# A change to a kernel

A Trainium2 kernel in Tile for eight cores. Each change is traced through the code before it is run; then its result is given, and at the end why.

## The inputs

From the reference program:

~~~python
D_MODEL = 1024
BATCH = 1
SEQ = 512
DEPTH = 1
HEAD_DIM = 64
DSA_HEADS = 8
DSA_LATENT = 128
IDX_HEADS = 8
IDX_DIM = 32
DSA_TOPK_MAX = 256
NSA_HEADS = 8
NSA_KV_HEADS = 2
NSA_GROUP = NSA_HEADS // NSA_KV_HEADS
CMP_LEN = 32
CMP_STRIDE = 16
CMP_HIDDEN = 128
SLC_LEN = 64
SLC_TOPN = 16
WINDOW = 512
FORCE_BONUS = 1e6
Q_BLOCK = 128
D_FF = 4 * D_MODEL
RMS_EPS = 1e-6
NEG_INF = -1e30
WIDTH_A = DSA_HEADS * HEAD_DIM
WIDTH_B = NSA_HEADS * HEAD_DIM
NSA_KV_W = NSA_KV_HEADS * HEAD_DIM
COL_SIZES = (WIDTH_A, DSA_LATENT, IDX_HEADS * IDX_DIM, IDX_DIM, IDX_HEADS,
             WIDTH_B, 6 * NSA_KV_W, 3 * NSA_HEADS, 2 * D_MODEL)
D_IN = WIDTH_A + DSA_LATENT + IDX_HEADS * IDX_DIM + IDX_DIM + IDX_HEADS + WIDTH_B + 6 * NSA_KV_W + 3 * NSA_HEADS + 2 * D_MODEL
kernel_name = "hybrid_dsa_nsa_gated_block"
_drawn_inputs = setup_float32
def setup_float32(seed: int = 0) -> dict:
    key = jax.random.key(0)
    ks = jax.random.split(key, 24)
    f32 = jnp.float32
    L, dh = DEPTH, HEAD_DIM
    def nrm(k, shape, scale):
        return jax.random.normal(k, shape, f32) * scale
    def gain(k, n):
        return 1.0 + 0.05 * jax.random.normal(k, (DEPTH, n), f32)
    return {
        "x": nrm(ks[0], (BATCH, SEQ, D_MODEL), 1.0),
        "g_mix": gain(ks[1], D_MODEL),
        "w_in": nrm(ks[2], (L, D_MODEL, D_IN), D_MODEL ** -0.5),
        "g_q_a": gain(ks[3], dh),
        "g_k_a": gain(ks[4], dh),
        "g_lat_a": gain(ks[5], DSA_LATENT),
        "w_uk_a": nrm(ks[6], (L, DSA_LATENT, dh), DSA_LATENT ** -0.5),
        "w_uv_a": nrm(ks[7], (L, DSA_LATENT, dh), DSA_LATENT ** -0.5),
        "g_q_b": gain(ks[8], dh),
        "g_kc_b": gain(ks[9], dh),
        "g_ks_b": gain(ks[10], dh),
        "g_kw_b": gain(ks[11], dh),
        "pe_cmp_b": nrm(ks[12], (L, CMP_LEN, dh), 0.1),
        "phi_k1_b": nrm(ks[13], (L, CMP_LEN * dh, CMP_HIDDEN), (CMP_LEN * dh) ** -0.5),
        "phi_k2_b": nrm(ks[14], (L, CMP_HIDDEN, dh), CMP_HIDDEN ** -0.5),
        "phi_v1_b": nrm(ks[15], (L, CMP_LEN * dh, CMP_HIDDEN), (CMP_LEN * dh) ** -0.5),
        "phi_v2_b": nrm(ks[16], (L, CMP_HIDDEN, dh), CMP_HIDDEN ** -0.5),
        "w_up_a": nrm(ks[17], (L, WIDTH_A, D_MODEL), WIDTH_A ** -0.5),
        "w_up_b": nrm(ks[18], (L, WIDTH_B, D_MODEL), WIDTH_B ** -0.5),
        "w_out": nrm(ks[19], (L, D_MODEL, D_MODEL), D_MODEL ** -0.5),
        "g_mlp": gain(ks[20], D_MODEL),
        "w_ff1": nrm(ks[21], (L, D_MODEL, D_FF), D_MODEL ** -0.5),
        "w_ff2": nrm(ks[22], (L, D_FF, D_MODEL), D_FF ** -0.5),
    }
def setup_float32(seed=0):
    import zlib
    import numpy as np
    out = dict(_drawn_inputs(seed))
    spreads = {}
    factors = {'g_q_a': 5.941,
     'g_k_a': 7.701,
     'g_lat_a': 3.301,
     'g_q_b': 8.0,
     'g_kc_b': 23.464,
     'g_ks_b': 8.0,
     'g_kw_b': 8.0,
     'pe_cmp_b': 3.113}
    for name, (base, spread) in spreads.items():
        noise = np.random.default_rng([zlib.crc32(name.encode()), seed]).standard_normal(out[name].shape)
        drawn = base * np.exp(spread * noise) if base else spread * noise
        out[name] = __import__('jax').numpy.asarray(drawn.astype(out[name].dtype))
    for name, factor in factors.items():
        out[name] = (out[name] * factor).astype(out[name].dtype)
    return out
def setup_inputs():
    return {k: jnp.asarray(v).astype(jnp.bfloat16) for k, v in setup_float32(0).items()}
~~~

## The kernel

This version passes the check below. Parts that the changes do not touch are left out, as marked.

~~~python
import numpy as np
import ml_dtypes
from contextlib import ExitStack
from concourse import mybir
import concourse.bass as bass
BF = mybir.dt.bfloat16
F16 = mybir.dt.float16
F32 = mybir.dt.float32
ACT = mybir.ActivationFunctionType
ALU = mybir.AluOpType
AX = mybir.AxisListType
NEG = -1e30
EPS = 1e-6
G8 = [list(range(8))]
C8 = ("core_a", "core_b", "hbm")
SYNC = mybir.DependencyInfo(mybir.DependencyClass.Sync, mybir.DependencyReason.DATA)
def input_shard_spec():
    return {
        "w_ff1": (None, None, C8),
        "w_ff2": (None, C8, None),
    }
def _tables():
# ... lines 23 to 31 left out
    U = np.zeros((128, 2, 8, 16))
# ... lines 33 to 54 left out
def kernel(tc, ins, outs):
    nc = tc.nc
    V, A, T, SP, PL = nc.vector, nc.scalar, nc.tensor, nc.sync, nc.gpsimd
# ... lines 58 to 65 left out
    vb_dram = nc.dram_tensor("vb_all", [64, 8, 256], F16)
    va_dram = nc.dram_tensor("va_all", [64, 8, 128], F16)
    with ExitStack() as es:
        P = es.enter_context(tc.sbuf_pool(name="sb", bufs=1))
        W2 = es.enter_context(tc.sbuf_pool(name="w2", bufs=5))
        psA = es.enter_context(tc.psum_pool(name="psA", bufs=2))
        psS = es.enter_context(tc.psum_pool(name="psS", bufs=3))
        psT = es.enter_context(tc.psum_pool(name="psT", bufs=2))
        psO = es.enter_context(tc.psum_pool(name="psO", bufs=1))
        def bank(pool, shape):
            n = int(np.prod(shape[1:]))
            t = pool.tile([128, 512], F32, tag="b", name="ps")
            ap = t[0:shape[0], 0:n]
            if len(shape) == 3:
                ap = ap.rearrange("p (a b) -> p a b", a=shape[1])
            elif len(shape) == 4:
                ap = ap.rearrange("p (a b c) -> p a b c", a=shape[1], b=shape[2])
            return ap
        es2 = ExitStack()
        pe_ = es2.enter_context(tc.sbuf_pool(name="early", bufs=1))
        early = {"xo", "junk", "widx", "wk4", "wkv", "wqb", "hT32", "dg", "kI", "acc"}
        WE = es2.enter_context(tc.sbuf_pool(name="we", bufs=2))
        def sb(name, shape, dt=BF, pool=None):
            return (pool or (pe_ if name in early else P)).tile(shape, dt, name=name)
# ... lines 90 to 92 left out
        A.dma_start(out=ident_t[:], in_=id_d[:, :])
        gm = sb("gm", [16, 128])
        A.dma_start(out=gm[0:8, :], in_=ins["g_mix"].rearrange("o (k p) -> (o k) p", p=128))
        A.dma_start(out=gm[8:16, :], in_=ins["g_mlp"].rearrange("o (k p) -> (o k) p", p=128))
# ... lines 97 to 110 left out
        def load(out, in_, after=None, small=False):
            d = SP.dma_start(out=out, in_=in_)
            if small:
                return
            n = 3 if es2 is not None and "loop" not in keep else 2
            if len(bulk) >= n:
                tc.add_manual_dep(d.ins, bulk[-n].ins.name, SYNC, reason="throttle")
            if after is not None:
                tc.add_manual_dep(d.ins, after.ins.name, SYNC, reason="order")
            bulk.append(d)
# ... lines 121 to 132 left out
        def loads2(after):
# ... lines 134 to 142 left out
            for kv, nm in enumerate("kv"):
                src = ins["phi_%s1_b" % nm][0].rearrange("(l r d) h -> r d l h", l=4, r=8)[bass.ds(pid, 1)].rearrange("o d l h -> (o d) l h")
                load(w1[:, kv], src, small=True)
            load(wc[:], wsrc[:, :, 512:640])
            SP.dma_start(out=wukv[:, 0], in_=ins["w_uk_a"][0])
# ... lines 148 to 152 left out
        def loads3(after):
            load(wgm[:], wsrc[:, :, bass.ds(pid * 256 + 2240, 256)], after)
            srcb = ins["w_up_b"][0].rearrange("(s q d) c -> s d q c", s=2, q=4, d=64)
            for s in range(2):
                load(wup[64 * s:64 * s + 64, 1], srcb[s])
            srca = ins["w_up_a"][0].rearrange("(q p) c -> p q c", q=4)
            for q in range(0, 4, 2):
                load(wup[:, 0, q:q + 2], srca[:, q:q + 2])
# ... lines 161 to 164 left out
        U = cbf[:, 280:536].rearrange("p (m c) -> p m c", m=2)
# ... lines 166 to 177 left out
        KT = sb("KT", [128, 8, 2, 64], F16)
# ... lines 179 to 181 left out
        gall = sb("gall", [128, 8, 2, 64], F16)
        xall = [sb("xall%d" % i, [128, 8, 8, n]) for i, n in enumerate((8, 24, 32))]
        xres = [sb("xres%d" % i, [128, 8, 32], F32) for i in range(2)]
        r2all = sb("r2all", [128, 8, 64], F32)
# ... lines 186 to 188 left out
        yall1 = [sb("yall1%d" % i, [n, 1, 8, 128]) for i, n in enumerate((128, 64, 64))]
        cc = es.enter_context(tc.collective(
            replica_groups=G8,
            shared_outs=[kIall[:], KT[:], zall[:], hall[:], gall[:], xall[0][:], xall[1][:], xall[2][:], xres[0][:], xres[1][:], r2all[:],
                         fall[0][:], fall[1][:], fall1[0][:], fall1[1][:], fall1[2][:], yall[0][:], yall[1][:], yall1[0][:], yall1[1][:], yall1[2][:], vb_dram[:, :, :], va_dram[:, :, :], KTa[:]],
            sems=25))
        sems = iter(cc.sems)
        def gather(dst, src, pat, rearr=False):
            s = next(sems)
            kw = {"rearrange" if rearr else "repeat": pat}
            inc = cc.remote_dma_broadcast_einops(dst, src, remote_sem=s, **kw)
            cc.wait_inc(s, inc, acquire=[dst])
        A2A = "R p S f -> S p R f"
        es.enter_context(tc.manual_schedule())
        nc.scalar.preload_act_table_set("natural_log_exp_and_others")
        epst = sb("epst", [128, 1], F32)
# ... lines 205 to 218 left out
        T.matmul(gps, lhsT=gm[:], rhs=ident[0:16, 0:16], start=True, stop=True)
# ... lines 220 to 226 left out
        V.tensor_tensor(out=Sf, in0=identf[:, 0:64], in1=identf[:, 64:128], op=ALU.add)
        junk = sb("junk", [64, 1024])
        ss = sb("ss", [64, 1], F32)
        A.activation(out=junk[:], in_=xo[:], func=ACT.Square, accum_out=ss[:])
        gT = sb("gT", [128, 16], F32)
        V.tensor_copy(gT[:], gps)
        hT32 = sb("hT32", [128, 8, 64], F32)
        V.tensor_tensor(out=hT32[:], in0=xps, in1=gT[:, 0:8].unsqueeze(2).to_broadcast([128, 8, 64]), op=ALU.mult)
        rr = sb("rr", [64, 1], F32)
        A.activation(out=rr[:], in_=ss[:], func=ACT.Ln, scale=1.0 / 1024, bias=epst[0:64, :])
        A.activation(out=rr[:], in_=rr[:], func=ACT.Exp, scale=-0.5)
        hhi = sb("hhi", [128, 8, 64])
        A.copy(hhi[:], hT32[:])
        dg = sb("dg", [64, 64], F32)
        V.tensor_scalar(out=dg[:], in0=ident[0:64, 0:64], scalar1=rr[:], scalar2=None, op0=ALU.mult)
        wk4 = sb("wk4", [128, 8, 4, 32])
        V.tensor_copy(wk4[:], widx[:, :, 256:288].unsqueeze(2).to_broadcast([128, 8, 4, 32]))
        rps = bank(psA, [128, 64])
        T.matmul(rps, lhsT=onesf[0:64, :], rhs=dg[:], start=True, stop=True)
        R = sb("R", [128, 64], F32)
        hlo = sb("hlo", [128, 8, 64])
        V.tensor_tensor(out=hlo[:], in0=hT32[:], in1=hhi[:], op=ALU.subtract)
# ... lines 249 to 251 left out
        def proj(out, lhs, hs=None):
            hs = hs or (hhi, hlo)
            n = 8 * len(hs)
            i = 0
            for h in hs:
                for k in range(8):
                    T.matmul(out, lhsT=lhs(k), rhs=h[:, k, :], start=(i == 0), stop=(i == n - 1))
                    i += 1
        def proj_tok(out, rhs, hs):
            n = 8 * len(hs)
            i = 0
            for h in hs:
                for k in range(8):
                    T.matmul(out, lhsT=h[:, k, :], rhs=rhs(k), start=(i == 0), stop=(i == n - 1))
                    i += 1
        def rstd(out, ps):
            A.activation(out=out, in_=ps, func=ACT.Ln, bias=epst[:])
            A.activation(out=out, in_=out, func=ACT.Exp, scale=-0.5)
        def sigm(out, e, in_, scale):
            A.activation(out=e, in_=in_, func=ACT.Exp, scale=-scale)
            PL.tensor_scalar(out=e, in0=e, scalar1=1e18, scalar2=None, op0=ALU.min)
            A.activation(out=e, in_=e, func=ACT.Ln, bias=onet[0:e.shape[0], :])
            A.activation(out=out, in_=e, func=ACT.Exp, scale=-1.0)
        kps = bank(psA, [128, 64])
        proj(kps, lambda k: wk4[:, k].rearrange("p a b -> p (a b)"))
        Rb2 = R[:].unsqueeze(1).to_broadcast([128, 2, 64])
        Rb4 = R[:].unsqueeze(1).to_broadcast([128, 4, 64])
        kI = sb("kI", [128, 64], F32)
        V.tensor_tensor(out=kI[:], in0=kps, in1=R[:], op=ALU.mult)
# ... lines 281 to 285 left out
        def warm(n, rhs):
            wb = bank(psT, [128, 512])
            for _ in range(n):
                T.matmul(wb, lhsT=ident, rhs=rhs, start=True, stop=True)
# ... lines 290 to 310 left out
        for pr in range(4):
# ... lines 312 to 323 left out
            rl = WE.tile([128, 512], F32, tag="rl", name="rl")
            for lo, hi in ((0, 512),) if pr < 3 else ((0, 256), (256, 512)):
                A.activation(out=rl[:, lo:hi], in_=lps[:, lo:hi], func=ACT.Relu)
                if pr == 0:
                    V.scalar_tensor_tensor(out=acc[:], in0=rl[:], scalar=wp[:, 0:1], in1=caus0, op0=ALU.mult, op1=ALU.add)
# ... lines 329 to 342 left out
        HR = (hr,)
        qbps = bank(psO, [128, 4, 64])
        def qbproj(ks):
            for k in ks:
                for q in range(4):
                    for h in range(2):
                        c = 256 * h + 64 * q
                        T.matmul(qbps[64 * h:64 * h + 64, q, :], lhsT=wqb[:, k, c:c + 64], rhs=hr[:, k, :],
                                 start=(k + q == 0), stop=(k == 7), skip_group_check=True)
        swp = bank(psA, [128, 2, 64])
        proj(swp[:, 0, :], lambda k: wkv[:, k, 256:384], HR)
        proj(swp[:, 1, :], lambda k: wkv[:, k, 512:640], HR)
        A.activation(out=sqk[:, 1:3], in_=swp, func=ACT.Square)
        qbproj((0, 1, 2, 3))
        sps = bank(psS, [128, 256])
# ... lines 358 to 360 left out
        T.matmul(k2, lhsT=blk64, rhs=sqk[:, 1:3], start=True, stop=True)
# ... lines 362 to 366 left out
        for rd in range(16):
            tkq.append(lambda rd=rd: V.max(out=m8[:, 8 * rd:8 * rd + 8], in_=sps if rd == 0 else wk[:]))
            if rd < 15:
                tkq.append(lambda rd=rd: V.match_replace(out=wk[:], in_to_replace=m8[:, 8 * rd:8 * rd + 8],
                                                         in_values=sps if rd == 0 else wk[:], imm_value=-3e38))
        def tk(n):
            for _ in range(n):
                if tkq:
                    tkq.pop(0)()
# ... lines 376 to 378 left out
        def merge1():
            tps = keep["tps"]
            T.matmul(tps, lhsT=swapf, rhs=m8[:], start=True, stop=True)
            V.tensor_tensor(out=tm[:], in0=m8[:], in1=tps[:, ::-1], op=ALU.max)
        def merge2():
            V.tensor_reduce(out=thr[:], in_=tm[:], axis=AX.X, op=ALU.min)
        def merge3():
            V.tensor_scalar(out=mneg[:], in0=sc[:], scalar1=thr[:], scalar2=NEG, op0=ALU.is_lt, op1=ALU.mult)
            keep["mneg"] = mneg
        rq = {nm: sb("rq" + nm, [128, 4, 64], F32) for nm in "ab"}
        def q1(nm, ps):
            sq = sb("sq" + nm, [128, 4, 64])
            A.activation(out=sq[:], in_=ps, func=ACT.Square)
            return sq
        def q2(nm, sq):
            ps = bank(psT if nm == "b" else psO, [128, 4, 64])
            T.matmul(ps, lhsT=blk64, rhs=sq[:], start=True, stop=True)
            rstd(rq[nm][:], ps)
        def q3(nm, ps):
            for s in range(2):
                sl = slice(64 * s, 64 * s + 64)
                (V if nm == "b" else PL).tensor_tensor(out=qbd[nm][sl, :, s], in0=ps[sl].rearrange("p q (g i) -> p g q i", g=4),
                                in1=rq[nm][sl].rearrange("p q (g i) -> p g q i", g=4), op=ALU.mult)
# ... lines 402 to 406 left out
        sqb = q1("b", qbps)
        vsp = bank(psA, [64, 2, 128])
        def vproj(ks):
            for k in ks:
                T.matmul(vsp, lhsT=hr[:, k, :], rhs=wkv[:, k, 256:768].rearrange("p (a b) -> p a b", b=128)[:, 1::2, :], start=(k == 0), stop=(k == 7))
# ... lines 412 to 425 left out
        def gatesig():
            gep = bank(psT, [128, 4, 24])
            for g in range(4):
                T.matmul(gep[:, g, :], lhsT=Eg[0:64, g, :], rhs=gbs[:], start=True, stop=True)
            gm1 = sb("gm1", [128, 4, 24], F32)
            V.tensor_tensor(out=gm1[:], in0=gep, in1=hm.unsqueeze(1).to_broadcast([128, 4, 24]), op=ALU.mult)
            gs = sb("gs", [128, 4, 3], F32)
            V.tensor_reduce(out=gs[:], in_=gm1[:].rearrange("p g (h m) -> p g m h", m=3), axis=AX.X, op=ALU.add)
            gse = sb("gse", [128, 4, 3], F32)
            sigm(gate[:], gse[:], gs[:], 1.0)
        cmp_ps = bank(psA, [64, 4, 64])
        for j in range(4):
            proj(cmp_ps[:, j, :], lambda k: wkv[:, k, 64 * j:64 * j + 64], HR)
        pep = bank(psT, [64, 4])
        T.matmul(pep, lhsT=pe2[:], rhs=ident[0:4, 0:4], start=True, stop=True)
# ... lines 441 to 443 left out
        def zmm():
            z_ = bank(psA, [128, 126])
            zp, bps = z_[:, 0:124].rearrange("p (a c) -> p a c", a=2), z_[:, 124:126]
            for kv in range(2):
# ... lines 448 to 459 left out
        es2.close()
        late = es.enter_context(tc.sbuf_pool(name="late", bufs=1, reuse_waits="tile"))
        Vt = sb("Vt", [128, 4, 384], F16)
        SP.dma_start(out=Vt[:, :, 128:384], in_=vb_dram[:, :, :].rearrange("(j i) r f -> (i r) j f", j=4))
        qa, qb = qbd["a"], qbd["b"]
        ca = {}
        def lat1():
            wuk2 = sb("wuk2", [128, 2, 64])
            PL.tensor_copy(wuk2[:], wukv[:, 0].unsqueeze(1).to_broadcast([128, 2, 64]))
            cps = bank(psO, [128, 64])
            proj(cps, lambda k: wc[:, k, :], HR)
            pc = sb("pc", [128, 64], F32)
            V.tensor_copy(pc[:], cps)
            sqc = sb("sqc", [128, 64])
            PL.tensor_tensor(out=sqc[:], in0=pc[:], in1=pc[:], op=ALU.mult)
            ca.update(wuk2=wuk2, pc=pc, sqc=sqc)
        def lat2():
            c2 = bank(psO, [128, 64])
            T.matmul(c2, lhsT=ones128, rhs=ca["sqc"][:], start=True, stop=True)
            rc = sb("rc", [128, 64], F32)
            rstd(rc[:], c2)
            ca["rc"] = rc
        def lat2b():
            chi = sb("chi", [128, 64], F16)
            V.scalar_tensor_tensor(out=chi[:], in0=ca["pc"][:], scalar=gvT[:, 0:1], in1=ca["rc"][:], op0=ALU.mult, op1=ALU.mult)
            ca["chi"] = chi
        def lat3():
            kap = bank(psO, [128, 64])
            T.matmul(kap, lhsT=ca["wuk2"][:].rearrange("p a b -> p (a b)"), rhs=ca["chi"][:], start=True, stop=True)
            pka = sb("pka", [128, 64], F32)
            A.copy(pka[:], kap)
            PL.tensor_tensor(out=sqk[:, 0], in0=pka[:], in1=pka[:], op=ALU.mult)
            ca["pka"] = pka
            vap = bank(psA, [64, 128])
            T.matmul(vap, lhsT=ca["chi"][:], rhs=wukv[:, 1].unsqueeze(1).to_broadcast([128, 2, 64]), start=True, stop=True)
            A.copy(Vo[:, 0:128], vap)
            gather(va_dram[:, :, :], Vo[:, 0:128], "R p f -> S p R f")
        def lat4():
            k2a = bank(psO, [128, 64])
            T.matmul(k2a, lhsT=blk64, rhs=sqk[:, 0], start=True, stop=True)
            rstd(rk[:, 0], k2a)
        def lat4b():
            PL.tensor_tensor(out=ca["pka"][:], in0=ca["pka"][:], in1=rk[:, 0], op=ALU.mult)
            PL.tensor_scalar(out=KTao[:], in0=ca["pka"][:], scalar1=kg[:, 0:1], scalar2=None, op0=ALU.mult)
            gather(KTa[:], KTao[:], "R p f -> S p R f")
        def qa1():
            qaps = bank(psA, [128, 4, 64])
            for q in range(4):
                proj(qaps[:, q, :], lambda k: wqa[:, k, 128 * q:128 * q + 128], HR)
            ca["qa"] = sb("qas", [128, 4, 64], F32)
            A.copy(ca["qa"][:], qaps)
            ca["sqa"] = q1("a", qaps)
        def qa2():
            q2("a", ca["sqa"])
        def qa3():
            q3("a", ca["qa"][:])
        keep["loop"] = 1
        oT = sb("oT", [128, 2, 4, 64], F16)
        def qg(b, g):
            return b[:, g].rearrange("p s q i -> p (s q i)")
        def compressed1():
            cs = bank(psT, [128, 4, 32])
            for g in range(4):
                o = cs[:, g, 0:31]
                T.matmul(o, lhsT=qg(qb, g), rhs=keep["kc"][:], start=True, stop=False)
                T.matmul(o, lhsT=Eg[0:64, g, :], rhs=cmask, start=False, stop=True)
            keep["cs"] = cs
        cm, csum, cw = (sb(n, [128, 4], F32) for n in ("cm", "csum", "cw"))
        ce = sb("ce", [128, 4, 31], F32)
        cp = sb("cp", [128, 4, 31], F16)
        def compressed2(between):
            cs = keep["cs"][:, :, 0:31]
            V.tensor_reduce(out=cm[:], in_=cs, axis=AX.X, op=ALU.max, negate=True)
            between()
            V.tensor_tensor(out=ce[:], in0=cs, in1=cm[:].unsqueeze(2).to_broadcast([128, 4, 31]), op=ALU.add)
            A.activation(out=ce[:], in_=ce[:], func=ACT.Exp)
        def compressed2c():
            PL.tensor_tensor(out=cw[:], in0=csum[:], in1=gate[:, :, 0], op=ALU.mult)
            PL.tensor_tensor(out=cw[:], in0=cw[:], in1=rowv, op=ALU.mult)
            PL.tensor_tensor(out=cp[:], in0=ce[:], in1=cw[:].unsqueeze(2).to_broadcast([128, 4, 31]), op=ALU.mult)
        def compressed3():
            ctp = bank(psT, [31, 4, 128])
            for g in range(4):
                T.matmul(ctp[:, g], lhsT=cp[:, g], rhs=ident, start=True, stop=True)
            return ctp
        def compressed4(Ob):
            T.matmul(Ob, lhsT=keep["vc"][:].rearrange("p a b -> p (a b)"), rhs=cpt[:], start=False, stop=True, skip_group_check=True)
        def scores(q, mi, g, s, stop, first=True):
            s3 = s.rearrange("p (i r) -> p i r", r=8)
            k = KT[:, :, mi - 1, 0:16 * (g + 1)] if mi else KTa[:, :, 0:16 * (g + 1)]
            T.matmul(s, lhsT=U[:, min(mi, 1)], rhs=Tpos[:, 384 - 128 * g:512], start=first, stop=False, skip_group_check=True)
            T.matmul(s3, lhsT=qg(q, g), rhs=k.rearrange("p r i -> p i r"), start=False, stop=stop, skip_group_check=True)
        def soft1(s, g, W2=W2):
            n = 128 * (g + 1)
            nm = W2.tile([128, 1], F32, tag="nm", name="nm")
            V.tensor_reduce(out=nm[:], in_=s, axis=AX.X, op=ALU.max, negate=True)
            pt = W2.tile([128, 512], F16, tag="pt", name="pt")
            sm = W2.tile([128, 1], F32, tag="sm", name="sm")
            A.activation(out=pt[:, 0:n], in_=s, func=ACT.Exp, bias=nm[:], accum_out=sm[:])
            return pt, sm
        def soft2(sm, g, gidx, W2=W2):
            rs = W2.tile([128, 1], F32, tag="rs", name="rs")
            V.reciprocal(rs[:], sm[:])
            dw = W2.tile([128, 128], F16, tag="dw", name="dw")
            if gidx is None:
                V.tensor_scalar(out=dw[:], in0=ident, scalar1=rs[:], scalar2=None, op0=ALU.mult)
            else:
                PL.tensor_scalar(out=dw[:], in0=ident, scalar1=rs[:], scalar2=gate[:, g, gidx:gidx + 1], op0=ALU.mult, op1=ALU.mult)
            return dw
        def transp(pt, dw, g, PT, eng, pool=psT):
            tp = bank(pool, [128, g + 1, 128])
            for j in range(g + 1):
                T.matmul(tp[:, j], lhsT=pt[:, 128 * j:128 * j + 128], rhs=dw[:], start=True, stop=True)
            if eng:
                eng(PT[:, 0:g + 1, g, :], tp)
            return tp
# ... lines 576 to 580 left out
        def step_tr(v, eng):
            mi, g, pt, sm, dw = ub[v]
            if v in half:
                eng(PTs[mi][:, 0:g + 1, g, :], half[v])
            else:
                half[v] = transp(pt, dw, g, PTs[mi], eng)
        def step_dw(v):
            mi, g, pt, sm, _ = ub[v]
            ub[v] = (mi, g, pt, sm, soft2(sm, g, mi))
        def step_pv(mi):
            if mi == 1:
                keep["Ob"] = bank(psO, [128, 4, 128])
            O = keep["Ob"]
            for j in range(4):
                T.matmul(O[:, j:4], lhsT=Vt[:, j, 128 * mi:128 * mi + 128], rhs=PTs[mi][:, j, j:4, :],
                         start=(mi == 1 and j == 0), stop=(j == 3), skip_group_check=True)
        nxt = {}
        def issue(u):
            mi, g = units[u]
            nxt[u] = bank(psS, [128, 128 * (g + 1)])
            scores(qb, mi, g, nxt[u], True)
# ... lines 602 to 621 left out
        def dsa_scores(g, pool):
            s = bank(pool, [128, 128 * (g + 1)])
            scores(qa, 0, g, s, False)
            keep["ts"][g] = s
        W4 = es.enter_context(tc.sbuf_pool(name="w4", bufs=4))
        st = {}
        def dsa_soft1(g):
            st[g] = soft1(keep["ts"][g], g, W4)
        def dsa_mask(g):
            sel = keep["mneg"]
            n = 128 * (g + 1)
            for half in range(2):
                lo, hi = 256 * half, min(256 * half + 256, n)
                if hi > lo:
                    T.matmul(keep["ts"][g][:, lo:hi], lhsT=Eh[:, half, g, :], rhs=sel[:, 0:hi - lo],
                             start=False, stop=(hi == n), skip_group_check=True)
        def dsa_tr(g, dws, eng, pool):
            transp(st[g][0], dws[g], g, PTs[0], eng, pool)
        def pv(O, g, gg):
            for j in range(g + 1):
                T.matmul(O[:, gg], lhsT=Vt[:, j, 0:128], rhs=PTs[0][:, j, g, :], start=(j == 0), stop=(j == g), skip_group_check=True)
        def heads(O, g0, cps_):
            for s in range(2):
                sl = slice(64 * s, 64 * s + 64)
                cps_[s](oT[sl, 0, :, 16 * g0:16 * g0 + 32].rearrange("p q (g i) -> p g q i", g=2),
                        O[sl, :, 64 * s:64 * s + 64].rearrange("p g (q i) -> p g q i", q=4))
        def out_heads(m, O, cps_):
            for s in range(2):
                sl = slice(64 * s, 64 * s + 64)
                cps_[s](oT[sl, m].rearrange("p q (g i) -> p g q i", g=4),
                        O[sl, :, 64 * s:64 * s + 64].rearrange("p g (q i) -> p g q i", q=4))
        z, zz = (sb(n, [128, 124], F32) for n in ("z", "zz"))
        ge = sb("ge", [128, 2, 62], F16)
        def za():
            zp = bank(psA, [128, 124])
            for r in range(8):
                T.matmul(zp, lhsT=ident, rhs=zall[:, r, :], start=(r == 0), stop=(r == 7))
            A.copy(z[:], zp)
            A.activation(out=zz[:], in_=zp, func=ACT.Square)
            PL.tensor_scalar(out=zz[:], in0=zz[:], scalar1=0.044715, scalar2=1.0, op0=ALU.mult, op1=ALU.add)
            PL.tensor_tensor(out=zz[:], in0=zz[:], in1=z[:], op=ALU.mult)
        def zb():
            A.activation(out=zz[:], in_=zz[:], func=ACT.Exp, scale=-2 * 0.7978845608028654)
            PL.tensor_scalar(out=zz[:], in0=zz[:], scalar1=1e18, scalar2=None, op0=ALU.min)
        def zc():
            A.activation(out=zz[:], in_=zz[:], func=ACT.Ln, bias=onet[:])
            A.activation(out=zz[:], in_=zz[:], func=ACT.Exp, scale=-1.0)
            PL.tensor_tensor(out=ge[:].rearrange("p a b -> p (a b)"), in0=zz[:], in1=z[:], op=ALU.mult)
        pkc = sb("pkc", [128, 31], F32)
        sqkc = sb("sqkc", [128, 31])
        def kc1():
            kv_ = bank(psT, [128, 159])
            kcp, vcp = kv_[:, 0:31], kv_[0:31, 31:159].rearrange("p (a b) -> p a b", a=2)
            for s in range(2):
                T.matmul(kcp[64 * s:64 * s + 64], lhsT=w2[:, 0], rhs=ge[:, 0, 31 * s:31 * s + 31], start=True, stop=True)
            for s in range(2):
                T.matmul(vcp[:, s], lhsT=ge[:, 1, 31 * s:31 * s + 31], rhs=w2[:, 1], start=True, stop=True)
            keep["kvc"] = kcp, vcp
        def kc1a():
            kcp, vcp = keep["kvc"]
            A.copy(pkc[:], kcp)
            A.activation(out=sqkc[:], in_=pkc[:], func=ACT.Square)
            vc = sb("vc", [31, 2, 64], F16)
            A.copy(vc[:], vcp)
            keep["vc"] = vc
        def kc2():
            kt_ = bank(psT, [128, 256])
            kp, keep["tps"] = kt_[:, 0:31], kt_[:, 128:256]
            T.matmul(kp, lhsT=blk64, rhs=sqkc[:], start=True, stop=True)
            keep["kp"] = kp
        def kc2a():
            kp = keep["kp"]
            rkc = sb("rkc", [128, 31], F32)
            rstd(rkc[:], kp)
            keep["rkc"] = rkc
        def table():
            nc.scalar.preload_act_table_set("exp_and_others")
        def kc3():
            rkc = keep["rkc"]
            kch = sb("kch", [128, 31], F16)
            PL.tensor_tensor(out=rkc[:], in0=pkc[:], in1=rkc[:], op=ALU.mult)
            PL.tensor_scalar(out=kch[:], in0=rkc[:], scalar1=kg[:, 3:4], scalar2=None, op0=ALU.mult)
            keep["kc"] = kch
        sg = sb("sg", [128, 8, 2, 64], F16)
        gps_ = []
        def gates(lo):
            for n in range(lo, lo + 4):
                e, k = n // 8, n % 8
                if k == 0:
                    gps_.append(bank(psA, [128, 8, 64]))
                T.matmul(gps_[e], lhsT=wgm[:, k, 128 * e:128 * e + 128], rhs=hall[:, :, k, :], start=(k == 0), stop=(k == 7))
        def tanh(e):
            A.activation(out=sg[:, :, e, :], in_=gps_[e], func=ACT.Tanh, scale=0.5)
        def g4(n):
            return lambda: gates(4 * n)
        keep["ts"] = {}
        def ds(g):
            return lambda: dsa_scores(g, psS)
        attend_b([[gatesig, zmm, 1, lat1], [lat2, lambda: warm(4, wc[:].rearrange("p k c -> p (k c)")[:, 0:512]), 1], [lat2b, lat3, za, 1], [lat4, zb, qa1, 1], [lat4b, zc, qa2, lambda: issue(7), g4(0), g4(1), kc1, 1],
                  [qa3, kc1a, kc2, 1], [table, g4(2), 2], [31]])
        step_dw(7)
        merge1()
        merge2()
        merge3()
        kc3()
        dsa_scores(3, psS)
        step_tr(5, A.copy)
        dsa_scores(2, psS)
        step_tr(6, A.copy)
        dsa_mask(3)
        dsa_mask(2)
        b10 = bank(psS, [128, 384])
        keep["ts"].update({1: b10[:, 0:256], 0: b10[:, 256:384]})
        scores(qa, 0, 1, keep["ts"][1], False)
        scores(qa, 0, 0, keep["ts"][0], False, False)
        dsa_mask(1)
        dsa_mask(0)
        dsa_soft1(3)
        compressed1()
        step_tr(7, None)
        gates(12)
        dsa_soft1(2)
        dsa_soft1(1)
        rss, dws = {}, {}
        def dsa_r(g):
            rss[g] = W4.tile([128, 1], F32, tag="rs", name="rs")
            V.reciprocal(rss[g][:], st[g][1][:])
        def dsa_d(g):
            dws[g] = W4.tile([128, 128], F16, tag="dw", name="dw")
            V.tensor_scalar(out=dws[g][:], in0=ident, scalar1=rss[g][:], scalar2=None, op0=ALU.mult)
        compressed2(lambda: dsa_r(3))
        dsa_soft1(0)
        dsa_r(2)
        dsa_d(3)
        dsa_d(2)
        step_tr(7, A.copy)
        dsa_tr(3, dws, A.copy, psS)
        V.tensor_reduce(out=csum[:], in_=ce[:], axis=AX.X, op=ALU.add)
        dsa_r(1)
        V.reciprocal(csum[:], csum[:])
        compressed2c()
        dsa_d(1)
        dsa_r(0)
        dsa_d(0)
        tanh(0)
        dsa_tr(2, dws, V.tensor_copy, psS)
        step_pv(2)
        SP.dma_start(out=Vt[:, :, 0:128], in_=va_dram[:, :, :].rearrange("(j i) r f -> (i r) j f", j=4))
        keep["late"] = 1
        wout = sb("wout", [128, 8, 1024], pool=late)
        for k in range(0, 8, 2):
            load(wout[:, k:k + 2], ins["w_out"][0].rearrange("(k p) c -> p k c", p=128)[:, k:k + 2])
        wf1 = sb("wf1", [128, 8, 512], pool=late)
        for k in range(0, 8, 4):
            load(wf1[:, k:k + 4], ins["w_ff1"][0].rearrange("(k p) c -> p k c", p=128)[:, k:k + 4])
        wf2 = sb("wf2", [128, 4, 1024], pool=late)
        load(wf2[:, 0:2], ins["w_ff2"][0].rearrange("(k p) c -> p k c", p=128)[:, 0:2])
        def up(ps, j, lo, hi):
            for cb in range(lo, hi):
                for q in range(4):
                    T.matmul(ps[:, cb - lo, :], lhsT=wup[:, j, q, 128 * cb:128 * cb + 128], rhs=oT[:, j, q, :], start=(q == 0), stop=(q == 3))
        gatesT = gall[:].rearrange("p (j r) e i -> p j (r e) i", j=2)
        mb = sb("mb", [128, 8, 64], F16, pool=late)
        ma = sb("ma", [128, 8, 64], F16, pool=late)
        mo = sb("mo", [128, 8, 64])
        Ob = keep["Ob"]
        Oa = [bank(psA, [128, 2, 128]) for _ in range(2)]
        cpt = sb("cpt", [31, 4, 128], F16)
        dsa_tr(1, dws, V.tensor_copy, psS)
        dsa_tr(0, dws, A.copy, psT)
        tanh(1)
        gather(gall[:].rearrange("p r e i -> p r (e i)"), sg[:].rearrange("p r e i -> p r (e i)"), A2A, rearr=True)
        pv(Oa[1], 3, 1)
        ctp = compressed3()
        pv(Oa[1], 2, 0)
        A.copy(cpt[:], ctp)
        heads(Oa[1], 2, (V.tensor_copy, V.tensor_copy))
        for g in (1, 0):
            pv(Oa[0], g, g)
        heads(Oa[0], 0, (V.tensor_copy, A.copy))
        compressed4(Ob)
        out_heads(1, Ob, (A.copy, A.copy))
        upa = [bank(psS, [128, 4, 64]) for _ in range(2)]
        for h in range(2):
            up(upa[h], 0, 4 * h, 4 * h + 4)
            V.scalar_tensor_tensor(out=ma[:, 4 * h:4 * h + 4], in0=gatesT[:, 0, 4 * h:4 * h + 4], scalar=1.0, in1=upa[h], op0=ALU.add, op1=ALU.mult)
        upb = [bank(psO, [128, 4, 64]), bank(psT, [128, 4, 64])]
        for h in range(2):
            up(upb[h], 1, 4 * h, 4 * h + 4)
        def mrg(n, c):
            cs_ = slice(2 * c, 2 * c + 2)
            if n == 0:
                V.scalar_tensor_tensor(out=mb[:, cs_], in0=gatesT[:, 1, cs_], scalar=1.0, in1=upb[c // 2][:, 2 * c % 4:2 * c % 4 + 2], op0=ALU.add, op1=ALU.mult)
            else:
                V.tensor_tensor(out=mo[:, cs_], in0=ma[:, cs_], in1=mb[:, cs_], op=ALU.add)
        for n, c in ((0, 0), (0, 1), (1, 0), (0, 2), (1, 1), (0, 3), (1, 2), (1, 3)):
            mrg(n, c)
        for k in range(3):
            V.tensor_scalar(out=wf1[:, k], in0=wf1[:, k], scalar1=gT[:, 8 + k:9 + k], scalar2=None, op0=ALU.mult)
        op = bank(psS, [128, 8, 64])
        for k0 in (0, 2, 4, 6):
            for ob in range(8):
                for k in range(k0, k0 + 2):
                    T.matmul(op[:, ob, :], lhsT=wout[:, k, 128 * ob:128 * ob + 128], rhs=mo[:, k, :], start=(k + ob == 0), stop=(k == 7), skip_group_check=True)
        for k in (3, 4, 5):
            A.activation(out=wf1[:, k], in_=wf1[:, k], func=ACT.Copy, scale=gT[:, 8 + k:9 + k])
        xq = ((0, 8), (8, 32), (32, 64))
        xb = [sb("xb%d" % i, [128, 8, hi - lo], pool=late) for i, (lo, hi) in enumerate(xq)]
        x1 = sb("x1", [128, 2, 8, 32], F32, pool=late)
        x1sq = sb("x1sq", [128, 8, 64], pool=late)
        for i, (lo, hi) in enumerate(xq):
            xd = V.scalar_tensor_tensor(out=xb[i][:], in0=op[:, :, lo:hi], scalar=0.5, in1=xT[:, :, lo:hi], op0=ALU.mult, op1=ALU.add)
            A.activation(out=x1sq[:, :, lo:hi], in_=xb[i][:], func=ACT.Square)
        for k in (6, 7):
            V.tensor_scalar(out=wf1[:, k], in0=wf1[:, k], scalar1=gT[:, 8 + k:9 + k], scalar2=None, op0=ALU.mult)
        load(wf2[:, 2:4], ins["w_ff2"][0].rearrange("(k p) c -> p k c", p=128)[:, 2:4], xd)
        for i in range(2):
            gather(xall[i][:], xb[i][:], "R p k f -> S p R k f")
        gather(xall[2][:], xb[2][:], "R p k f -> S p R k f")
        warm(4, wout[:, 0, 0:512])
        r2o = sb("r2o", [128, 64], F32)
        uT = [sb("uT%d" % th, [128, 4, 256], pool=late) for th in range(2)]
        WU = es.enter_context(tc.sbuf_pool(name="wu", bufs=6))
        def ff1(i, f):
            lo, hi = xq[i]
            n, th = hi - lo, lo // 32
            fp = bank(psA, [128, 8, n])
            for k in range(8):
                T.matmul(fp, lhsT=wf1[:, k, 128 * f:128 * f + 128], rhs=xall[i][:, :, k, :], start=(k == 0), stop=(k == 7))
            c = 8 * (lo % 32)
            dst = uT[th][:, f, c:c + 8 * n].rearrange("p (b a) -> p a b", a=8)
            ur = WU.tile([128, 8, 32], F32, tag="ur", name="ur")[:, :, 0:n]
            A.activation(out=ur, in_=fp, func=ACT.Relu)
            if i < 2 and f % 2 == 0:
                V.tensor_tensor(out=dst, in0=ur, in1=ur, op=ALU.mult)
            else:
                A.activation(out=dst, in_=ur, func=ACT.Square)
        fo = [sb("fo%d" % th, [128, 8, 256], pool=late) for th in range(2)]
        def ff2(th, lo, hi, between=None):
            n = hi - lo
            m = 256 // n
            for d2 in range(8 // m):
                dp = bank(psS, [128, m, n])
                for f in range(4):
                    for e in range(m):
                        d = m * d2 + e
                        T.matmul(dp[:, e], lhsT=wf2[:, f, 128 * d:128 * d + 128], rhs=uT[th][:, f, lo:hi],
                                 start=(f + e == 0), stop=(f == 3), skip_group_check=True)
                if d2 == 0 and between:
                    between()
                i0 = 32 * th + lo // 8
                V.tensor_tensor(out=fo[th][:, m * d2:m * d2 + m, lo:hi].rearrange("p e (i r) -> p e i r", r=8),
                                in0=dp.rearrange("p e (i r) -> p e i r", r=8),
                                in1=r2all[:, :, i0:i0 + n // 8].rearrange("p r i -> p i r").unsqueeze(1).to_broadcast([128, m, n // 8, 8]), op=ALU.mult)
        x1t = {}
        def residual(th, lo, hi):
            m = min(128, hi - lo)
            n = (hi - lo) // m
            ps = bank(psO, [m, n, 128])
            for j in range(n):
                T.transpose(ps[:, j], xn[th][:].rearrange("p a b -> p (a b)")[:, lo + m * j:lo + m * j + m], identf)
            t = sb("x1t%d%d" % (th, lo), [m, n, 128], F32, pool=late)
            A.copy(t[:], ps)
            x1t[th, lo] = t
        def finish(th, lo, hi, src, dstall):
            m = min(128, hi - lo)
            n = (hi - lo) // m
            yp = bank(psT, [m, n, 128])
            for e in range(n):
                for r in range(8):
                    T.matmul(yp[:, e], lhsT=src[:, r, m * e:m * e + m], rhs=ident, start=(r == 0), stop=(r == 7))
            y = sb("y%d%d" % (th, lo), [m, n, 128])
            V.tensor_tensor(out=y[:], in0=yp, in1=x1t[th, lo][:], op=ALU.add)
            gather(dstall, y[:], "R p j f -> S p j R f")
            for e in range(n):
                row = 256 * th + lo + m * e
                SP.dma_start(out=outs[0][0][row:row + m, :], in_=dstall[:, e].rearrange("p a b -> p (a b)"))
        def finish0(lo, hi, src, dstall):
            m = hi - lo
            t = sb("t%d" % lo, [128, m], F32, pool=late)
            V.tensor_reduce(out=t[:], in_=src[:].rearrange("p r i -> p i r"), axis=AX.X, op=ALU.add)
            V.tensor_tensor(out=t[:], in0=t[:], in1=xn[0][:].rearrange("p a b -> p (a b)")[:, lo:hi], op=ALU.add)
            return t
        def finish0b(lo, hi, t, dstall):
            m = hi - lo
            yp = bank(psT, [m, 128])
            T.transpose(yp, t[:], identf)
            y = sb("y%d%d" % (0, lo), [m, 1, 128])
            V.tensor_copy(y[:, 0], yp)
            gather(dstall, y[:], "R p j f -> S p j R f")
            SP.dma_start(out=outs[0][0][lo:hi, :], in_=dstall[:, 0].rearrange("p a b -> p (a b)"))
        xn = [sb("xn%d" % th, [128, 32, 8], F32, pool=late) for th in range(2)]
        pcs = ((0, 128), (128, 192), (192, 256))
        for i in range(2):
            for f in range(4):
                ff1(i, f)
                if i + f == 0:
                    s1p = bank(psT, [128, 64])
                    for k in range(8):
                        T.matmul(s1p, lhsT=ones128, rhs=x1sq[:, k, :], start=(k == 0), stop=(k == 7))
                    V.tensor_scalar(out=r2o[:], in0=s1p, scalar1=0.125, scalar2=EPS, op0=ALU.mult, op1=ALU.add)
                    V.reciprocal(r2o[:], r2o[:])
                    gather(r2all[:], r2o[:], "R p f -> S p R f")
                    for h in range(2):
                        ts_ = slice(32 * h, 32 * h + 32)
                        V.scalar_tensor_tensor(out=x1[:, h], in0=op[:, :, ts_], scalar=0.5, in1=xT[:, :, ts_], op0=ALU.mult, op1=ALU.add)
                        gather(xres[h][:], x1[:, h], A2A, rearr=True)
        for h in range(2):
            PL.tensor_copy(xn[h][:], xres[h][:].rearrange("p a b -> p b a"))
        def ff2g(j):
            ff2(0, 128 * j, 128 * j + 128)
            gather(fall[j][:], fo[0][:, :, 128 * j:128 * j + 128], A2A, rearr=True)
        ff1(2, 0)
        ff2g(0)
        for f in range(1, 4):
            ff1(2, f)
        t0 = finish0(0, 128, fall[0], None)
        ff2g(1)
        finish0b(0, 128, t0, yall[0][:])
        for j, (lo, hi) in enumerate(pcs):
            ff2(1, lo, hi)
            gather(fall1[j][:], fo[1][:, :, lo:hi], A2A, rearr=True)
            if j == 0:
                residual(1, lo, hi)
            if j == 1:
                residual(0, 128, 256)
                finish(0, 128, 256, fall[1], yall[1][:])
        for j, (lo, hi) in enumerate(pcs):
            if j:
                residual(1, lo, hi)
            finish(1, lo, hi, fall1[j], yall1[j][:])
~~~

## The check

Each version is built for the chip and then run in the instruction-level simulator with its race detector on. The run must end, and the outputs must be finite and agree with the reference within bounds. A version can fail by a data race, a semaphore race, a deadlock, NaN or inf, wrong values, a read of memory that it has not written, or a refusal by the build. The simulator fills memory that was never written with NaN and refuses most reads of bytes that still belong to an earlier tile. Tile gives a tile its slot at its first write; tiles of one tag take their slots in the order in which the code first writes them, while other ready work may be reordered; a deadlock over slots is found when the kernel is built.

## Change 1, to the kernel above

~~~diff
--- before.py
+++ after.py
@@ -841,20 +841,23 @@
         warm(4, wout[:, 0, 0:512])
         r2o = sb("r2o", [128, 64], F32)
         uT = [sb("uT%d" % th, [128, 4, 256], pool=late) for th in range(2)]
-        WU = es.enter_context(tc.sbuf_pool(name="wu", bufs=6))
-        def ff1(i, f):
+        WU = es.enter_context(tc.sbuf_pool(name="wu", bufs=3))
+        def ff1(i, f0, f1, vec=False):
             lo, hi = xq[i]
-            n, th = hi - lo, lo // 32
-            fp = bank(psA, [128, 8, n])
-            for k in range(8):
-                T.matmul(fp, lhsT=wf1[:, k, 128 * f:128 * f + 128], rhs=xall[i][:, :, k, :], start=(k == 0), stop=(k == 7))
+            n, th, m = hi - lo, lo // 32, f1 - f0
+            fp = bank(psA, [128, m, 8 * n])
+            for f in range(f0, f1):
+                for k in range(8):
+                    T.matmul(fp[:, f - f0].rearrange("p (r t) -> p r t", r=8), lhsT=wf1[:, k, 128 * f:128 * f + 128], rhs=xall[i][:, :, k, :],
+                             start=(f == f0 and k == 0), stop=(k == 7), skip_group_check=True)
             c = 8 * (lo % 32)
-            dst = uT[th][:, f, c:c + 8 * n].rearrange("p (b a) -> p a b", a=8)
-            ur = WU.tile([128, 8, 32], F32, tag="ur", name="ur")[:, :, 0:n]
-            A.activation(out=ur, in_=fp, func=ACT.Relu)
-            if i < 2 and f % 2 == 0:
-                V.tensor_tensor(out=dst, in0=ur, in1=ur, op=ALU.mult)
+            dst = uT[th][:, f0:f1, c:c + 8 * n].rearrange("p f (b a) -> p f a b", a=8)
+            src = fp.rearrange("p f (a b) -> p f a b", a=8)
+            ur = WU.tile([128, 512], F32, tag="ur", name="ur")[:, 0:8 * n * m].rearrange("p (f a b) -> p f a b", f=m, a=8)
+            if vec:
+                V.scalar_tensor_tensor(out=dst, in0=src, scalar=0.0, in1=src, op0=ALU.max, op1=ALU.mult)
             else:
+                A.activation(out=ur.rearrange("p f a b -> p (f a b)"), in_=fp.rearrange("p f c -> p (f c)"), func=ACT.Relu)
                 A.activation(out=dst, in_=ur, func=ACT.Square)
         fo = [sb("fo%d" % th, [128, 8, 256], pool=late) for th in range(2)]
         def ff2(th, lo, hi, between=None):
@@ -912,10 +915,9 @@
             SP.dma_start(out=outs[0][0][lo:hi, :], in_=dstall[:, 0].rearrange("p a b -> p (a b)"))
         xn = [sb("xn%d" % th, [128, 32, 8], F32, pool=late) for th in range(2)]
         pcs = ((0, 128), (128, 192), (192, 256))
-        for i in range(2):
-            for f in range(4):
-                ff1(i, f)
-                if i + f == 0:
+        for i, f0, f1, vec in ((0, 0, 4, True), (1, 0, 2, False), (1, 2, 4, True)):
+                ff1(i, f0, f1, vec)
+                if i == 0:
                     s1p = bank(psT, [128, 64])
                     for k in range(8):
                         T.matmul(s1p, lhsT=ones128, rhs=x1sq[:, k, :], start=(k == 0), stop=(k == 7))
@@ -931,10 +933,9 @@
         def ff2g(j):
             ff2(0, 128 * j, 128 * j + 128)
             gather(fall[j][:], fo[0][:, :, 128 * j:128 * j + 128], A2A, rearr=True)
-        ff1(2, 0)
+        ff1(2, 0, 2)
         ff2g(0)
-        for f in range(1, 4):
-            ff1(2, f)
+        ff1(2, 2, 4)
         t0 = finish0(0, 128, fall[0], None)
         ff2g(1)
         finish0b(0, 128, t0, yall[0][:])
~~~

### Trace

1. The hunks, in order.
 - Pool `wu`: `bufs=6` becomes `bufs=3`; tag `ur` becomes `[128, 512]` F32.
 - `ff1(i, f0, f1, vec)`: one `psA` bank holds `m = f1 - f0` blocks of `8*n` columns; `start` is set once per bank, and `skip_group_check=True` is added.
 - `dst` gains an f dimension in `uT[th]`; `src` is a view of `fp` in PSUM.
 - With `vec`, one VectorE `scalar_tensor_tensor` reads `src` twice; otherwise ScalarE does Relu and then Square through `ur`.
 - The first loop becomes three trips, and the test `i + f == 0` becomes `i == 0`.
 - The third piece becomes `ff1(2, 0, 2)`, `ff2g(0)`, `ff1(2, 2, 4)`.

2. Space of `wu`. Before, 6 slots of 8*32*4 = 1024 bytes made 6144 bytes. Now 3 slots of 512*4 = 2048 bytes make 6144 bytes. The pool total is unchanged.

3. Does each grouped output fit one bank of 512 fp32?
 - (0,0,4): n = 8, m = 4, so 4*64 = 256 columns.
 - (1,0,2) and (1,2,4): n = 24, m = 2, so 2*192 = 384.
 - (2,0,2) and (2,2,4): n = 32, m = 2, so 2*256 = 512, exactly full.

 `bank` takes the 3-D branch and returns `[128, m, 8n]`. `fp[:, f - f0].rearrange("p (r t) -> p r t", r=8)` is `[128, 8, n]`, the shape of `xall[i][:, :, k, :]`. The shapes match on all five calls.

4. Does a single `start` corrupt the other blocks? On the first trip f = 0, k = 0 has `start=True`. By the Trainium skill on PSUM, that clears the written-bits of the whole 2 KiB bank over the quadrants written, and all 128 partitions are written. For f = 1, k = 0 the flag is `start=(f == f0 and k == 0)` = False, the bits of columns 64 to 127 are clear, and the matmul overwrites. For k = 1 to 7 the bits are set and the matmul adds. In the middle, f = 2 begins at column 128, also clear; the last, f = 3, covers 192 to 255. A start on every f would not have hurt finished blocks' data either, but it is not used. The blocks use disjoint columns, so the sums are right. The `stop=(k == 7)` on each block changes no bit.

5. Do the output columns go to the right tokens? `src = fp.rearrange("p f (a b) -> p f a b", a=8)` has a = rank and b = token in the piece, in agreement with `(r t)`. `dst` splits `(b a)` and presents `f a b`, so rank a and token b land at column c + 8*b + a, as in the old form.
 - i = 0: lo = 0, th = 0, c = 0, columns 0 to 63.
 - i = 1: lo = 8, th = 0, c = 64, columns 64 to 255.
 - i = 2: lo = 32, th = 1, c = 0, columns 0 to 255.

 The f ranges 0:4, 0:2 with 2:4, and 0:2 with 2:4 cover every f. `ff2(0, 0, 128)` therefore finds its columns written in `uT[0]` for all four f before it reads; `ff2(1, ...)` comes after `ff1(2, 2, 4)`. No hole is found.

6. The ScalarE path. `ur` is sliced to `8*n*m` columns (384 or 512) and viewed `f a b`; Relu writes it flat from a flat `fp`, and Square reads it as `f a b` into `dst`. The flat order f, a, b is the same on both sides. `dst` has a partition dimension and three free ones (steps 256, 1 and 8), and bf16 goes to SBUF, so the PSUM width rule is not touched. PSUM as an ACTIVATE input is allowed.

7. In the `vec` calls `ur` is requested but nothing writes it. Could that consume one of three slots for ever? A slot is given at the first write, and no first write exists, so it takes none. The written `ur` tiles are those of (1,0,2), (2,0,2) and (2,2,4): three tiles for three slots, with no wait for a slot at all.

8. The `vec` instruction: `V.scalar_tensor_tensor(out=dst, in0=src, scalar=0.0, in1=src, op0=ALU.max, op1=ALU.mult)`. Its arithmetic is max(x, 0) * x, which is the squared Relu, so the formula is right. Is each operand legal? `src` is a view of `fp`, and `fp` is `bank(psA, ...)`, a PSUM tile. Both `in0` and `in1` are tensor inputs, and both lie in PSUM.

 The Trainium skill on PSUM states that a VectorE instruction may take at most one tensor input from PSUM, and that given two, trn2 reads the second as zeros and reports no error. The exceptions are pointer scalars and the match-value pairs; `in1` is neither, and the `0.0` is an immediate. That both operands name the same bytes is not listed as an exception.

 The removed line, `V.tensor_tensor(out=dst, in0=ur, in1=ur, op=ALU.mult)`, read both inputs from `ur` in SBUF, after ScalarE had moved the bank there. That evacuation is what the new branch drops.

9. Does the kernel elsewhere give VectorE two PSUM tensors? `merge1` takes `m8` (SBUF) with `tps`. `finish` takes `yp` with `x1t`, which `residual` first copies to SBUF. `mrg` takes `gatesT` (SBUF) with `upb`. `x1` takes `op` with `xT`. The printed lines show no such pair, so the new instruction is the first of its kind here.

10. What follows from step 8? If it were executed as the chip does it, (0,0,4) would give max(x,0)*0 = 0 in `uT[0]` columns 0 to 63 for all f, and (1,2,4) would give 0 in columns 64 to 255 for f = 2 and 3. `fo[0]` would then lose most of the feed-forward term, for a wrong and finite output. A builder that enforces the operand rule would refuse the instruction first. The printed lines do not show whether the builder or the simulator does so.

11. The moved block under `if i == 0`. It now runs once, after all four f of piece 0, instead of after f = 0. `x1sq`, `op` and `xT` are written before it; `gather(r2all...)` and the two `xres` gathers are still issued once each, in the same order, so `next(sems)` is taken the same number of times. `s1p` comes from `psT`, separate from `psA`. Nothing that feeds (0,0,4) waits on `r2all`, so no cycle forms between cores. `ff2` still reads `r2all` after it.

12. `psA` has two banks, and the calls alternate between them. The reuse by (1,2,4) waits for the `vec` reader of (0,0,4), which waits only on its own matmuls. No deadlock over slots appears.

13. Weighing. Grouping, bits, layout, coverage, slots and gathers all hold. The one fault is certain on every schedule: two PSUM tensor inputs on VectorE in the first `ff1` call. It breaks a hardware operand rule that is visible from the operands' memory space when the instruction is made, so a refusal by the build is forecast as the first failure. Wrong values come next if the instruction gets through, and a pass is left only if both the builder and the simulator ignore the rule.

Verdict before the run: the build refuses it (chance of passing: 24 in 100).

### Result

The version was refused by the build.

~~~text
AssertionError: scalar_tensor_tensor: in0 and in1 cannot both be in PSUM; an instruction reads at most one non-scalar input from PSUM (copy one to SBUF first)
~~~

## Trying a fix

Step 8 found it: in the `vec` branch `in0=src` and `in1=src` are both the `psA` bank, the pair that the message names for `scalar_tensor_tensor`. A repair needs one SBUF operand; `ur` is already requested there, and VectorE can fill it.

~~~diff
--- before.py
+++ after.py
@@ -856,5 +856,6 @@
             ur = WU.tile([128, 512], F32, tag="ur", name="ur")[:, 0:8 * n * m].rearrange("p (f a b) -> p f a b", f=m, a=8)
             if vec:
-                V.scalar_tensor_tensor(out=dst, in0=src, scalar=0.0, in1=src, op0=ALU.max, op1=ALU.mult)
+                V.tensor_scalar(out=ur.rearrange("p f a b -> p (f a b)"), in0=fp.rearrange("p f c -> p (f c)"), scalar1=0.0, scalar2=None, op0=ALU.max)
+                V.tensor_tensor(out=dst, in0=ur, in1=ur, op=ALU.mult)
             else:
                 A.activation(out=ur.rearrange("p f a b -> p (f a b)"), in_=fp.rearrange("p f c -> p (f c)"), func=ACT.Relu)
~~~

VectorE now reads the bank once, into `ur`, and squares from SBUF, so the rule holds and the value stays max(x, 0) squared. Five `ur` tiles now share three slots; the fourth and fifth wait for readers of the first and second, which come earlier in the code, so no cycle forms. The space total is unchanged. What remains is a fault hidden by the refusal, in the grouped matmuls or the four-dimensional `dst`; both look sound. Chance of passing: 88 in 100.

The patched version passed the check.

The run confirms that a single PSUM read into `ur` meets the operand rule, and that the grouped form passes with it; the patched version was not run on a chip. The patch cures the fault. It gives up the one fused instruction of the `vec` branch for two on VectorE, and leaves `src` unused. ScalarE's Relu into `ur`, as in the `else` branch, is another way to fill it.

## Why change 1 failed

The rule that decides the case is the Trainium skill's PSUM limit for VectorE: at most one tensor input may lie in PSUM, and the builder asserts it when the instruction is made. Before the change ScalarE's Relu moved the bank into `ur`, so VectorE's multiply read only SBUF. The build refuses the failing version, so no program exists and nothing reaches a chip.

The trace in hindsight. Step 8 decided the case, and its reading of both inputs holds.

Steps 10 and 13 left open whether the builder enforces the limit; the message settles that. Steps 9 and 11 rested partly on `xT`, whose definition is left out. The trace named no second fault, and the grouping, layout and moved block that it closed also stand in the patched version, which passed. Step 7's count changes there: the `vec` calls now write `ur`, so five tiles share the three slots, and the run found no deadlock.

To carry over. For each VectorE instruction that a change adds or rewrites, trace each tensor input, views included, to its pool: at most one may lie in PSUM, even if both name the same tile. Pointer scalars do not count, nor do the inputs of the match-value pairs. Fusing away the copy out of PSUM is one way to break the rule.
